# A change to a kernel

A Trainium2 kernel in Tile. Each change is traced through the code before it is run; then its result is given, and at the end why.

## The inputs

From the reference program:

~~~python
D_MODEL = 1024
BATCH = 1
SEQ = 1024
DEPTH = 1
SB_HEADS = 8
SB_HEAD_DIM = 64
SB_WIDTH = SB_HEADS * SB_HEAD_DIM
SB_BLOCK = 128
GLA_HEADS = 4
GLA_DK = 64
GLA_DV = 128
GLA_KW = GLA_HEADS * GLA_DK
GLA_VW = GLA_HEADS * GLA_DV
GLA_RANK = 16
GLA_TAU = 16.0
GLA_CHUNK = 64
D_FF = 2816
CONV_WIDTH = 3
EPS = 1e-6
IN_SIZES = (SB_WIDTH, SB_WIDTH, SB_WIDTH,
            GLA_KW, GLA_KW, GLA_VW, GLA_VW,
            GLA_RANK,
            D_MODEL, D_MODEL)
IN_TOTAL = sum(IN_SIZES)
kernel_name = "hybrid_stickbreak_gla_convffn"
_drawn_inputs = setup_inputs
def setup_inputs(seed: int = 0) -> dict:
    key = jax.random.key(seed)
    ks = jax.random.split(key, 16)
    f32 = jnp.float32
    def nrm(k, shape, scale):
        return jax.random.normal(k, shape, f32) * scale
    return {
        "x": jax.random.normal(ks[0], (BATCH, SEQ, D_MODEL), f32),
        "norm_mix_g": 1.0 + nrm(ks[1], (DEPTH, D_MODEL), 0.02),
        "w_in": nrm(ks[2], (DEPTH, D_MODEL, IN_TOTAL), D_MODEL ** -0.5),
        "b_gate": nrm(ks[3], (DEPTH, 2, D_MODEL), 0.02),
        "w_alpha_up": nrm(ks[4], (DEPTH, GLA_RANK, GLA_KW), GLA_RANK ** -0.5),
        "b_alpha": nrm(ks[5], (DEPTH, GLA_KW), 0.1),
        "gla_norm_g": 1.0 + nrm(ks[6], (DEPTH, GLA_VW), 0.02),
        "w_branch_sb": nrm(ks[7], (DEPTH, SB_WIDTH, D_MODEL), SB_WIDTH ** -0.5),
        "w_branch_gla": nrm(ks[8], (DEPTH, GLA_VW, D_MODEL), GLA_VW ** -0.5),
        "w_out": nrm(ks[9], (DEPTH, D_MODEL, D_MODEL), D_MODEL ** -0.5),
        "norm_ffn_g": 1.0 + nrm(ks[10], (DEPTH, D_MODEL), 0.02),
        "w_ffn_in": nrm(ks[11], (DEPTH, D_MODEL, 2 * D_FF), D_MODEL ** -0.5),
        "conv_w": nrm(ks[12], (DEPTH, CONV_WIDTH, D_FF), CONV_WIDTH ** -0.5),
        "conv_b": nrm(ks[13], (DEPTH, D_FF), 0.01),
        "w_ffn_out": nrm(ks[14], (DEPTH, D_FF, D_MODEL), D_FF ** -0.5),
        "norm_final_g": 1.0 + nrm(ks[15], (D_MODEL,), 0.02),
    }
def setup_inputs(seed=0):
    import zlib
    import numpy as np
    out = dict(_drawn_inputs(seed))
    spreads = {}
    factors = {'norm_mix_g': 3.195,
     'b_gate': 8.0,
     'b_alpha': 3.611,
     'gla_norm_g': 8.0,
     'norm_ffn_g': 11.425,
     'conv_b': 31.669,
     'norm_final_g': 8.188}
    for name, (base, spread) in spreads.items():
        noise = np.random.default_rng([zlib.crc32(name.encode()), seed]).standard_normal(out[name].shape)
        drawn = base * np.exp(spread * noise) if base else spread * noise
        out[name] = __import__('jax').numpy.asarray(drawn.astype(out[name].dtype))
    for name, factor in factors.items():
        out[name] = (out[name] * factor).astype(out[name].dtype)
    return out
~~~

## The kernel

This version passes the check below. Parts that the changes do not touch are left out, as marked.

~~~python
from contextlib import ExitStack
import concourse.bass as bass
import concourse.tile as tile
from concourse import mybir
from concourse.masks import make_identity
from concourse._compat import with_exitstack
F32 = mybir.dt.float32
F32R = mybir.dt.float32r
AF = mybir.ActivationFunctionType
ALU = mybir.AluOpType
PSUM = bass.MemoryType.PSUM
DRAM = bass.MemoryType.DRAM
P = 128
D = 1024
S = 1024
NT = S // P
NK = D // P
HALF = 512
SBH, SBD = 8, 64
GH, GK, GV = 4, 64, 128
RANK = 16
DFF = 2816
NF = DFF // P
EPS = 1e-6
TAU = 16.0
C_SQ, C_SK, C_SV = 0, 512, 1024
C_GQ, C_GK, C_GV, C_GR, C_GA = 1536, 1792, 2048, 2560, 3072
C_GATE = 3088
GROUPS = [(f, min(3, NF - f)) for f in range(0, NF, 3)]
@with_exitstack
def block_kernel(ctx: ExitStack, tc: tile.TileContext, x, norm_mix_g, w_in, b_gate, w_alpha_up, b_alpha,
                 gla_norm_g, w_branch_sb, w_branch_gla, w_out, norm_ffn_g, w_ffn_in, conv_w, conv_b,
                 w_ffn_out, norm_final_g, out):
    nc = tc.nc
    x, out = x[0], out[0]
    w_in, w_alpha_up, w_out = w_in[0], w_alpha_up[0], w_out[0]
    w_branch_sb, w_branch_gla = w_branch_sb[0], w_branch_gla[0]
    w_ffn_in, w_ffn_out = w_ffn_in[0], w_ffn_out[0]
    uid = [0]
    def nm(s):
# ... lines 41 to 48 stand in the diff
    def mul(o, a, b):
        nc.vector.tensor_tensor(out=o, in0=a, in1=b, op=ALU.mult)
    def add(o, a, b):
        nc.vector.tensor_tensor(out=o, in0=a, in1=b, op=ALU.add)
    def split(h, l, src):
        nc.scalar.copy(h, src)
        sub(l, src, h.bitcast(F32))
    ident = cp.tile([P, P], F32, tag="ident", name="ident")
    make_identity(nc, ident)
    ones = cp.tile([P, P], F32, tag="ones", name="ones")
    nc.gpsimd.memset(ones, 1.0)
    eps = cp.tile([P, 1], F32, tag="eps", name="eps")
    nc.gpsimd.memset(eps, EPS)
    def wslab(src, view, shape):
        raw = wp.tile([P, 1024], F32, tag="wraw", name=nm("wraw"))
        nc.sync.dma_start(raw.rearrange(view, **shape), src)
        h = wp.tile([P, 1024], F32R, tag="wh", name=nm("wh"))
        l = wp.tile([P, 1024], F32R, tag="wl", name=nm("wl"))
        split(h, l, raw)
        return h.rearrange(view, **shape), l.rearrange(view, **shape)
    def wcols(w, c0, nk=NK):
        c = 1024 // nk
        return wslab(w[:, c0:c0 + c].rearrange("(k p) c -> p k c", p=P), "p (k c) -> p k c", dict(k=nk))
    def wrows(w, k0, c0):
        return wslab(w[k0 * P:(k0 + 2) * P, c0:c0 + 512].rearrange("(k p) c -> p k c", p=P),
                     "p (k c) -> p k c", dict(k=2))
    vecs = [(b_gate.rearrange("a b (k p) -> (a b k) p", p=P), 16),
            (b_alpha.rearrange("a (k p) -> (a k) p", p=P), 2),
            (gla_norm_g.rearrange("a (k p) -> (a k) p", p=P), 4),
            (conv_w.rearrange("a b (k p) -> (a b k) p", p=P), 3 * NF),
            (conv_b.rearrange("a (k p) -> (a k) p", p=P), NF)]
    NV = sum(n for _, n in vecs)
    V_BG, V_BA, V_GG, V_CW, V_CB = 0, 16, 18, 22, 22 + 3 * NF
# ... lines 82 to 89 stand in the diff
        ss = pool.tile([P, 1], F32, tag="ss", name=nm("ss"), bufs=2)
        nc.scalar.activation(dst, src, AF.Square, accum_out=ss)
        rs = pool.tile([P, 1], F32, tag="rs", name=nm("rs"), bufs=2)
        nc.scalar.activation(rs, ss, AF.Sqrt, bias=eps, scale=1.0 / D)
        ri = pool.tile([P, 1], F32, tag="ri", name=nm("ri"), bufs=2)
        nc.vector.reciprocal(ri, rs)
        nc.vector.scalar_tensor_tensor(out=dst, in0=src, scalar=ri, in1=g, op0=ALU.mult, op1=ALU.mult)
    def turn(src, i, dh, dl):
        for q in range(2):
            pt = bank(*TR)
            for k in range(4):
                nc.tensor.transpose(pt[:, k * P:(k + 1) * P], src[:, (4 * q + k) * P:(4 * q + k + 1) * P], ident)
            pv = pt.rearrange("p (k c) -> p k c", k=4)
            h = dh[:, 4 * q:4 * q + 4, i * P:(i + 1) * P]
            nc.scalar.copy(h, pv)
            sub(dl[:, 4 * q:4 * q + 4, i * P:(i + 1) * P], pv, h.bitcast(F32))
    def fm(wh, wl, rh, rl, nk, half, tag=MM, m=P):
        pt = bank(*tag)
        c = slice(half * HALF, (half + 1) * HALF)
        for k in range(nk):
            for n, (a, b) in enumerate(((wh, rh), (wh, rl), (wl, rh))):
                nc.tensor.matmul(pt, a[:, k, :], b[:, k, c], start=(k == 0 and n == 0), stop=(k == nk - 1 and n == 2))
        return pt
    def tm(lh, ll, slabs, tiles, done):
        nk = 2 * len(slabs)
        pts = [bank(*ALLB[n]) for n in range(len(tiles))]
        for j, mk in enumerate(slabs):
            h, l = mk()
            for n, i in enumerate(tiles):
                for kk in range(2):
                    k = 2 * j + kk
                    t = slice(i * P, (i + 1) * P)
                    for m, (a, b) in enumerate(((lh, h), (lh, l), (ll, h))):
                        nc.tensor.matmul(pts[n], a[:, k, t], b[:, kk, :],
# ... lines 124 to 130 stand in the diff
            xt = st.tile([P, D], F32, tag="xt", name=nm("xt"))
            nc.sync.dma_start(xt, x[i * P:(i + 1) * P, :])
            xn = st.tile([P, D], F32, tag="xn", name=nm("xn"))
            norm_rows(cp, xt, gb, xn, "m")
            turn(xn, i, xh, xl)
        vrow = st.tile([NV, P], F32, tag="vrow", name="vrow", bufs=1)
        r = 0
        for src, n in vecs:
            nc.scalar.dma_start(vrow[r:r + n, :], src)
            r += n
        vcol = cp.tile([P, NV], F32, tag="vcol", name="vcol")
        pt = bank(*PV)
        nc.tensor.transpose(pt[:, 0:NV], vrow, ident[0:NV, 0:NV])
        nc.vector.tensor_copy(vcol, pt[:, 0:NV])
        nbal = cp.tile([P, 2], F32, tag="nbal", name="nbal")
        nc.vector.tensor_scalar(out=nbal, in0=vcol[:, V_BA:V_BA + 2], scalar1=-1.0, scalar2=None, op0=ALU.mult)
    def col(v, i):
        return vcol[:, v + i:v + i + 1]
    osb_d = dp.tile([SBH * SBD, S], F32, tag="osb_d", name="osb_d")
    ogl_d = dp.tile([GH * GV, S], F32, tag="ogl_d", name="ogl_d")
    gate_d = dp.tile([2 * D, S], F32, tag="gate_d", name="gate_d")
    def gate(g):
# ... lines 153 to 162 stand in the diff
            nc.scalar.copy(vt[i][:, :, 0:SBD], pv)
            sub(vt[i][:, :, SBD:P], pv, vt[i][:, :, 0:SBD].bitcast(F32))
        def qk_proj(j):
            t = {n: at.tile([P, S], F32R, tag=n, name=nm(n), bufs=2) for n in ("sq0", "sq1", "kh0", "kh1", "kl")}
            lo, hi = slice(0, 64), slice(64, 128)
            wh, wl = wcols(w_in, C_SQ + j * P)
            for half in range(2):
                c = slice(half * HALF, (half + 1) * HALF)
                pt = fm(wh, wl, xh, xl, NK, half)
                for s_, a, b in (("sq0", lo, hi), ("sq1", hi, lo)):
                    nc.scalar.copy(t[s_][a, c], pt[a])
                    sub(t[s_][b, c], pt[a], t[s_][a, c].bitcast(F32))
            wh, wl = wcols(w_in, C_SK + j * P)
            for half in range(2):
                c = slice(half * HALF, (half + 1) * HALF)
                pt = fm(wh, wl, xh, xl, NK, half)
                for s_, a, b in (("kh0", lo, hi), ("kh1", hi, lo)):
                    nc.scalar.copy(t[s_][a, c], pt[a])
                    nc.scalar.copy(t[s_][b, c], pt[a])
                    sub(t["kl"][a, c], pt[a], t[s_][a, c].bitcast(F32))
            return t
        def attend(j, t):
            for tp in range(NT // 2):
                for e in range(2):
                    sq, kh = t[f"sq{e}"], t[f"kh{e}"]
                    own = slice(e * 64, e * 64 + 64)
                    ng = (2 * tp + 2 + 3) // 4
                    ah = [at.tile([P, 4, 2 * P], F32R, tag="ah", name=nm("ah"), bufs=3) for _ in range(ng)]
                    al = [at.tile([P, 4, 2 * P], F32R, tag="al", name=nm("al"), bufs=3) for _ in range(ng)]
                    for ii in range(2):
                        i = 2 * tp + ii
                        nb = i + 1
                        cuts = [(0, nb)] if nb <= 4 else [(4, nb), (0, 4)]
                        last = None
                        for b0, b1 in cuts:
                            w = (b1 - b0) * P
                            z = bank(*ZZ)
                            cs = slice(b0 * P, b1 * P)
                            ts_ = slice(i * P, (i + 1) * P)
                            nc.tensor.matmul(z[:, 0:w], sq[:, ts_], kh[:, cs], start=True, stop=False)
                            nc.tensor.matmul(z[:, 0:w], sq[own, ts_], t["kl"][own, cs], start=False, stop=True)
                            be = at.tile([P, HALF], F32, tag="be", name=nm("be"), bufs=3)
                            nc.scalar.activation(be[:, 0:w], z[:, 0:w], AF.Sigmoid, scale=SBD ** -0.5)
                            ke = at.tile([P, HALF + 4], F32, tag="ke", name=nm("ke"), bufs=3)
                            nc.scalar.activation(ke[:, 0:w], z[:, 0:w], AF.Sigmoid, scale=-SBD ** -0.5)
# ... lines 208 to 213 left out
                            else:
                                nc.gpsimd.tensor_scalar(out=ke[:, w:w + 1], in0=last[:, 0:1], scalar1=1.0,
                                                        scalar2=0.0, op0=ALU.mult, op1=ALU.add)
                            kr = ke[:, 0:w][:, ::-1]
                            nc.vector.tensor_tensor_scan(out=kr, data0=kr, data1=zero_bc(w),
                                                         initial=ke[:, w:w + 1], op0=ALU.mult, op1=ALU.add)
                            mul(be[:, 0:w], be[:, 0:w], ke[:, 1:w + 1])
                            last = ke
                            g = b0 // 4
                            pt = bank(*TR)
                            for b in range(b0, b1):
                                nc.tensor.transpose(pt[:, (b - b0) * P:(b - b0 + 1) * P],
                                                    be[:, (b - b0) * P:(b - b0 + 1) * P], ident)
                            pv = pt[:, 0:w].rearrange("p (b t) -> p b t", t=P)
                            d = ah[g][:, 0:b1 - b0, ii * P:(ii + 1) * P]
                            nc.scalar.copy(d, pv)
                            sub(al[g][:, 0:b1 - b0, ii * P:(ii + 1) * P], pv, d.bitcast(F32))
                    po = bank(*PV)
                    head = 2 * j + e
                    nb = 2 * tp + 2
                    for b in range(nb):
                        c0 = 0 if b < nb - 1 else P
                        for n, a in enumerate((ah, al)):
                            nc.tensor.matmul(po[:, c0:2 * P], vt[b][:, head, :], a[b // 4][:, b % 4, c0:],
                                             start=(b == 0 and n == 0), stop=(b == nb - 1 and n == 1))
                    ot = at.tile([64, 2 * P], F32, tag="ot", name=nm("ot"), bufs=2)
                    nc.scalar.copy(ot, po[64:128, 0:2 * P])
                    o = at.tile([64, 2 * P], F32, tag="o", name=nm("o"), bufs=2)
                    add(o, po[0:64, 0:2 * P], ot)
                    nc.sync.dma_start(osb_d[head * 64:(head + 1) * 64, tp * 2 * P:(tp + 1) * 2 * P], o)
        zero = cp.tile([P, 1], F32, tag="zero", name="zero")
        nc.gpsimd.memset(zero, 0.0)
        def zero_bc(w):
            return zero.to_broadcast([P, w])
        tm(xh, xl, [lambda k=k: wrows(w_in, 2 * k, C_SV) for k in range(4)], range(NT), v_done)
# ... lines 249 to 260 stand in the diff
        split(aw[:, :, 0:RANK], aw[:, :, RANK:], araw)
        up = gl.tile([2 * RANK, GH * GK], F32, tag="up", name="up")
        nc.sync.dma_start(up[0:RANK, :], w_alpha_up)
        nc.sync.dma_start(up[RANK:, :], w_alpha_up)
        ga = gl.tile([2 * RANK, S], F32, tag="ga", name="ga")
        for half in range(2):
            c = slice(half * HALF, (half + 1) * HALF)
            pt = bank(*MM)
            for k in range(NK):
                for n, b in enumerate((xh, xl)):
                    nc.tensor.matmul(pt[0:2 * RANK], aw[:, k, :], b[:, k, c],
                                     start=(k == 0 and n == 0), stop=(k == NK - 1 and n == 1))
            nc.scalar.copy(ga[:, c], pt[0:2 * RANK])
        def decay(p):
            t1 = gl.tile([P, S], F32, tag="t1", name=nm("t1"))
            t2 = gl.tile([P, S], F32, tag="t2", name=nm("t2"))
            for half in range(2):
                c = slice(half * HALF, (half + 1) * HALF)
                pt = bank(*ZZ)
                nc.tensor.matmul(pt, up[:, p * P:(p + 1) * P], ga[:, c], start=True, stop=True)
                nc.scalar.activation(t1[:, c], pt, AF.Abs, bias=col(V_BA, p))
                nc.scalar.activation(t2[:, c], pt, AF.Relu, bias=nbal[:, p:p + 1], scale=-1.0)
            nc.scalar.activation(t1, t1, AF.Exp, scale=-1.0)
            nc.scalar.activation(t1, t1, AF.Ln, bias=1.0)
            add(t2, t2, t1)
            ncum = gl.tile([P, NT, P], F32, tag="ncum", name=nm("ncum"))
            for n in range(NT):
                nc.vector.tensor_tensor_scan(out=ncum[:, n, :], data0=ones, data1=t2[:, n * P:(n + 1) * P],
                                             initial=0.0, op0=ALU.mult, op1=ALU.add)
            mid, end = ncum[:, :, P // 2 - 1:P // 2], ncum[:, :, P - 1:P]
            dm = gl.tile([P, NT, P], F32, tag="t1", name=nm("dm"))
            de = gl.tile([P, NT, P], F32, tag="t2", name=nm("de"))
            sub(dm, ncum, mid.to_broadcast([P, NT, P]))
            sub(de, ncum, end.to_broadcast([P, NT, P]))
            eq = gl.tile([P, NT, P], F32, tag="eq", name=nm("eq"))
            ek = gl.tile([P, NT, P], F32, tag="ek", name=nm("ek"))
            ee = gl.tile([P, NT, P], F32, tag="ee", name=nm("ee"))
            nc.scalar.activation(eq, dm, AF.Exp, scale=-1.0 / TAU)
            nc.scalar.activation(ek, dm, AF.Exp, scale=1.0 / TAU)
            nc.scalar.activation(ee, de, AF.Exp, scale=1.0 / TAU)
            emid = gl.tile([P, NT], F32, tag="emid", name=nm("emid"), bufs=2)
            eend = gl.tile([P, NT], F32, tag="eend", name=nm("eend"), bufs=2)
            nc.scalar.activation(emid, mid.rearrange("p n o -> p (n o)"), AF.Exp, scale=-1.0 / TAU)
            nc.scalar.activation(eend, end.rearrange("p n o -> p (n o)"), AF.Exp, scale=-1.0 / TAU)
            fl = lambda a: a.rearrange("p n c -> p (n c)")
            return fl(eq), fl(ek), fl(ee), emid, eend
        gv = [gl.tile([P, GH * GV], F32, tag=f"gv{i}", name=f"gv{i}") for i in range(NT)]
        def gv_done(i, pt):
            if i % 2:
                nc.vector.tensor_copy(gv[i], pt)
            else:
                nc.scalar.copy(gv[i], pt)
        def gla_pair(p, dec):
            eq, ek, ee, emid, eend = dec
            qd = gl.tile([P, S], F32, tag="qd", name=nm("qd"))
            ki = gl.tile([P, S], F32, tag="ki", name=nm("ki"))
            ke = gl.tile([P, S], F32, tag="ke", name=nm("ke"))
            wh, wl = wcols(w_in, C_GQ + p * P)
            for half in range(2):
                c = slice(half * HALF, (half + 1) * HALF)
                pt = fm(wh, wl, xh, xl, NK, half)
                nc.vector.scalar_tensor_tensor(out=qd[:, c], in0=pt, scalar=GK ** -0.5, in1=eq[:, c],
                                               op0=ALU.mult, op1=ALU.mult)
            wh, wl = wcols(w_in, C_GK + p * P)
            for half in range(2):
                c = slice(half * HALF, (half + 1) * HALF)
                pt = fm(wh, wl, xh, xl, NK, half)
                mul(ki[:, c], pt, ek[:, c])
                mul(ke[:, c], pt, ee[:, c])
            kt = gl.tile([P, NT, P], F32, tag="kt", name=nm("kt"))
            for q in range(2):
                pt = bank(*TR)
                for n in range(4):
                    i = 4 * q + n
                    nc.tensor.transpose(pt[:, n * P:(n + 1) * P], ke[:, i * P:(i + 1) * P], ident)
                nc.scalar.copy(kt[:, 4 * q:4 * q + 4, :], pt.rearrange("p (n c) -> p n c", n=4))
            sm = gl.tile([P, NT, P], F32, tag="sm", name=nm("sm"))
            st = None
            for n in range(NT - 1):
                pt = bank(*PV)
                nc.tensor.matmul(pt[:, 0:2 * GV], kt[:, n, :], gv[n][:, p * 2 * GV:(p + 1) * 2 * GV],
                                 start=True, stop=True)
                new = gl.tile([P, GV], F32, tag="state", name=nm("state"), bufs=2)
                for e in range(2):
                    r = slice(e * 64, e * 64 + 64)
                    src = pt[r, e * GV:(e + 1) * GV]
                    if st is None:
                        nc.vector.tensor_copy(new[r], src)
                    else:
                        nc.vector.scalar_tensor_tensor(out=new[r], in0=st[r], scalar=eend[r, n:n + 1], in1=src,
                                                       op0=ALU.mult, op1=ALU.add)
                st = new
                nc.gpsimd.tensor_scalar(out=sm[:, n + 1, :], in0=st, scalar1=emid[:, n + 1:n + 2], scalar2=0.0,
                                        op0=ALU.mult, op1=ALU.add)
            for e in range(2):
                h = 2 * p + e
                r = slice(e * 64, e * 64 + 64)
                wh, wl = wcols(w_in, C_GR + h * P)
                rs = gl.tile([P, S], F32, tag="rs", name=nm("rs"))
                for half in range(2):
                    c = slice(half * HALF, (half + 1) * HALF)
                    pt = fm(wh, wl, xh, xl, NK, half)
                    nc.scalar.activation(rs[:, c], pt, AF.Sigmoid)
                    mul(rs[:, c], pt, rs[:, c])
                ot = gl.tile([P, S], F32, tag="ot", name=nm("ot"))
                sq = gl.tile([P, S], F32, tag="sq", name=nm("sq"))
                for half in range(2):
                    c = slice(half * HALF, (half + 1) * HALF)
                    pa = bank(*ZZ)
                    for n in range(4):
                        t = slice((4 * half + n) * P, (4 * half + n + 1) * P)
                        nc.tensor.matmul(pa[:, n * P:(n + 1) * P], ki[r, t], qd[r, t], start=True, stop=True)
                    a = gl.tile([P, 4, P], F32, tag="a", name=nm("a"), bufs=2)
                    nc.scalar.copy(a, pa.rearrange("p (n t) -> p n t", n=4))
                    nc.gpsimd.affine_select(out=a, in_=a, pattern=[[0, 4], [1, P]], compare_op=ALU.is_ge,
                                            fill=0.0, base=0, channel_multiplier=-1)
                    po = bank(*TR)
                    prev = None
                    for n in range(4):
                        i = 4 * half + n
                        t = slice(i * P, (i + 1) * P)
                        d = po[:, n * P:(n + 1) * P]
                        m = nc.tensor.matmul(d, gv[i][:, h * GV:(h + 1) * GV], a[:, n, :], start=True, stop=(i == 0))
                        if prev is not None:
                            after(m, prev)
                        prev = m
                        if i > 0:
                            prev = nc.tensor.matmul(d, sm[r, i, :], qd[r, t], start=False, stop=True)
                    nc.scalar.copy(ot[:, c], po)
                    nc.scalar.activation(sq[:, c], po, AF.Square)
                for half in range(2):
                    c = slice(half * HALF, (half + 1) * HALF)
                    pm = bank(*ZZ)
                    nc.tensor.matmul(pm, ones, sq[:, c], start=True, stop=True)
                    nc.scalar.activation(sq[:, c], pm, AF.Sqrt, bias=eps, scale=1.0 / GV)
                    nc.vector.reciprocal(sq[:, c], sq[:, c])
                    nc.vector.scalar_tensor_tensor(out=ot[:, c], in0=ot[:, c], scalar=col(V_GG, h), in1=sq[:, c],
                                                   op0=ALU.mult, op1=ALU.mult)
                    mul(ot[:, c], ot[:, c], rs[:, c])
                nc.sync.dma_start(ogl_d[h * P:(h + 1) * P, :], ot)
        def after(b, a):
            tc.add_manual_dep(b.ins, a.ins.name,
                              mybir.DependencyInfo(mybir.DependencyClass.NoSync, mybir.DependencyReason.DATA),
                              reason="bank order")
        d0 = decay(0)
# ... lines 406 to 523 stand in the diff
def kernel(**inputs):
    import numpy as _np
    import concourse.bacc as _bacc
    import concourse.tile as _tile
    from concourse import mybir as _mybir
    from concourse.bass_utils import run_bass_kernel_spmd as _run
    nc = _bacc.Bacc("TRN2", target_bir_lowering=False, num_devices=1)
    arrays, args = {}, []
    for name in _INS:
        a = _np.ascontiguousarray(inputs[name])
        arrays[f"in_{name}_dram"] = a
        args.append(nc.dram_tensor(f"in_{name}_dram", a.shape, _mybir.dt.from_np(a.dtype), kind="ExternalInput").ap())
    for i, (shape, dtype) in enumerate(_OUTS):
        dt = _mybir.dt.from_np(_np.dtype(dtype))
        args.append(nc.dram_tensor(f"out_{i}_dram", shape, dt, kind="ExternalOutput").ap())
    with _tile.TileContext(nc) as tc:
        block_kernel(tc, *args)
    r = _run(nc, [arrays], core_ids=[0])
    return r.results[0]["out_0_dram"]
~~~

## The check

Each version is built for the chip and then run in the instruction-level simulator with its race detector on. The run must end, and the outputs must be finite and agree with the reference within bounds. A version can fail by a data race, a semaphore race, a deadlock, NaN or inf, wrong values, a read of memory that it has not written, or a refusal by the build. The simulator fills memory that was never written with NaN and refuses most reads of bytes that still belong to an earlier tile. Tile gives a tile its slot at its first write; tiles of one tag take their slots in the order in which the code first writes them, while other ready work may be reordered; a deadlock over slots is found when the kernel is built.

## Change 1, to the kernel above

~~~diff
--- before.py
+++ after.py
@@ -41,8 +41,6 @@
         uid[0] += 1
         return f"{s}_{uid[0]}"
     cp = ctx.enter_context(tc.tile_pool(name="cp", bufs=1))
-    xp = ctx.enter_context(tc.tile_pool(name="xp", bufs=1))
-    wp = ctx.enter_context(tc.tile_pool(name="wp", bufs=2))
     dp = ctx.enter_context(tc.tile_pool(name="dp", bufs=1, space=DRAM))
     def sub(o, a, b):
         nc.vector.tensor_tensor(out=o, in0=a, in1=b, op=ALU.subtract)
@@ -82,8 +80,11 @@
     ps = ctx.enter_context(tc.tile_pool(name="ps", bufs=1, space=PSUM))
     def bank(tag, n):
         return ps.tile([P, 512], F32, tag=tag, name=nm(tag), bufs=n)
-    MM, ZZ, TR, PV = ("mm", 3), ("zz", 2), ("tr", 2), ("pv", 1)
-    ALLB = [MM, ZZ, TR, MM, ZZ, TR, MM, PV]
+    MM, ZZ, TR, PV = ("mm", 2), ("zz", 2), ("tr", 2), ("pv", 2)
+    ALLB = [MM, ZZ, TR, PV, MM, ZZ, TR, PV]
+    hp = ExitStack()
+    xp = hp.enter_context(tc.tile_pool(name="xp", bufs=1, reuse_waits="tile"))
+    wp = hp.enter_context(tc.tile_pool(name="wp", bufs=2, reuse_waits="tile"))
     xh = xp.tile([P, NK, S], F32R, tag="xh", name="xh_mix")
     xl = xp.tile([P, NK, S], F32R, tag="xl", name="xl_mix")
     def norm_rows(pool, src, g, dst, tag):
@@ -124,7 +125,7 @@
                                          start=(k == 0 and m == 0), stop=(k == nk - 1 and m == 2))
         for n, i in enumerate(tiles):
             done(i, pts[n])
-    with tc.tile_pool(name="st", bufs=3) as st:
+    with tc.tile_pool(name="st", bufs=3, reuse_waits="tile") as st:
         gb = st.tile([P, D], F32, tag="gb", name="gb_mix", bufs=1)
         nc.scalar.dma_start(gb, norm_mix_g.to_broadcast([P, D]))
         for i in range(NT):
@@ -153,10 +154,10 @@
         wh, wl = wcols(w_in, C_GATE + g * P)
         for half in range(2):
             pt = fm(wh, wl, xh, xl, NK, half)
-            sg = cp.tile([P, HALF], F32, tag="sg", name=nm("sg"), bufs=2)
+            sg = xp.tile([P, HALF], F32, tag="sg", name=nm("sg"), bufs=2)
             nc.scalar.activation(sg, pt, AF.Sigmoid, bias=col(V_BG, g))
             nc.sync.dma_start(gate_d[g * P:(g + 1) * P, half * HALF:(half + 1) * HALF], sg)
-    with tc.tile_pool(name="at", bufs=1) as at:
+    with tc.tile_pool(name="at", bufs=1, reuse_waits="tile") as at:
         vt = [at.tile([P, SBH, P], F32R, tag=f"v{i}", name=f"v{i}") for i in range(NT)]
         def v_done(i, pt):
             pv = pt.rearrange("p (h d) -> p h d", h=SBH)
@@ -249,12 +250,11 @@
         t = qk_proj(0)
         for j in range(SBH // 2):
             nxt = qk_proj(j + 1) if j + 1 < SBH // 2 else None
-            if nxt is None:
-                for g in range(3):
-                    gate(g)
+            for g in range(2 * j, 2 * j + 2):
+                gate(g)
             attend(j, t)
             t = nxt
-    with tc.tile_pool(name="gl", bufs=1) as gl:
+    with tc.tile_pool(name="gl", bufs=1, reuse_waits="tile") as gl:
         araw = gl.tile([P, NK, RANK], F32, tag="araw", name="araw")
         nc.sync.dma_start(araw, w_in[:, C_GA:C_GA + RANK].rearrange("(k p) c -> p k c", p=P))
         aw = gl.tile([P, NK, 2 * RANK], F32R, tag="aw", name="aw")
@@ -406,118 +406,229 @@
         tm(xh, xl, [lambda k=k: wrows(w_in, 2 * k, C_GV) for k in range(4)], range(NT), gv_done)
         gla_pair(0, d0)
         gla_pair(1, decay(1))
-        for g in range(3, 16):
+        for g in range(8, 16):
             gate(g)
-    with tc.tile_pool(name="yp", bufs=1) as yp:
-        oh, ol = {}, {}
-        for nme, src in (("sb", osb_d), ("gl", ogl_d)):
-            oh[nme] = yp.tile([P, 4, S], F32R, tag="oh" + nme, name="oh" + nme)
-            ol[nme] = yp.tile([P, 4, S], F32R, tag="ol" + nme, name="ol" + nme)
-            for k in range(4):
-                raw = yp.tile([P, S], F32, tag="oraw", name=nm("oraw"), bufs=2)
-                nc.sync.dma_start(raw, src[k * P:(k + 1) * P, :])
-                split(oh[nme][:, k, :], ol[nme][:, k, :], raw)
-        yh = xp.tile([P, NK, S], F32R, tag="xh", name="yh")
-        yl = xp.tile([P, NK, S], F32R, tag="xl", name="yl")
-        for i2 in range(NK // 2):
-            ws = {"sb": wcols(w_branch_sb, i2 * 256, 4), "gl": wcols(w_branch_gla, i2 * 256, 4)}
-            for ii in range(2):
-                i = 2 * i2 + ii
-                for half in range(2):
-                    c = slice(half * HALF, (half + 1) * HALF)
+    hp.close()
+    qp = ExitStack()
+    qpool = qp.enter_context(tc.tile_pool(name="qp", bufs=1, reuse_waits="tile"))
+    w2 = qp.enter_context(tc.tile_pool(name="w2", bufs=1, reuse_waits="tile"))
+    def quad(tag, n):
+        return [qpool.tile([P, 4, HALF], F32R, tag=tag, name=nm(tag), bufs=n) for _ in range(2)]
+    def piece(src):
+        h = w2.tile([P, HALF], F32R, tag="h2", name=nm("h2"), bufs=9)
+        l = w2.tile([P, HALF], F32R, tag="l2", name=nm("l2"), bufs=9)
+        hv, lv = (a.rearrange("p (k c) -> p k c", k=src.shape[1]) if len(src.shape) == 3 else a for a in (h, l))
+        split(hv, lv, src)
+        return h, l
+    def raw4():
+        return w2.tile([P, 1024], F32, tag="r4", name=nm("r4"), bufs=3)
+    def mac(pt, ops, k, n, first, last):
+        (wh, wl), (rh, rl) = ops
+        for kk in range(k):
+            for m, (a, b) in enumerate(((wh, rh), (wh, rl), (wl, rh))):
+                nc.tensor.matmul(pt, a(kk), b(kk), start=first and kk == 0 and m == 0,
+                                 stop=last and kk == k - 1 and m == 2)
+    AA, BB, CC, DD = ("mm", 2), ("zz", 2), ("tr", 2), ("pv", 2)
+    qa = {}
+    h_d = dp.tile([S, D], F32, tag="h_d", name="h_d")
+    with tc.tile_pool(name="mid", bufs=1, reuse_waits="tile") as mid:
+        gf = mid.tile([P, D], F32, tag="gf", name="gf")
+        nc.scalar.dma_start(gf, norm_ffn_g.to_broadcast([P, D]))
+        yq = {}
+        def merge(th):
+            o = {}
+            for b, src in enumerate((osb_d, ogl_d)):
+                o[b] = quad("qk", 6)
+                for k in range(4):
+                    raw = mid.tile([P, HALF], F32, tag="oraw", name=nm("oraw"), bufs=2)
+                    nc.sync.dma_start(raw, src[k * P:(k + 1) * P, th * HALF:(th + 1) * HALF])
+                    split(o[b][0][:, k, :], o[b][1][:, k, :], raw)
+            for i2 in range(NK // 2):
+                raws = []
+                for w in (w_branch_sb, w_branch_gla):
+                    raw = raw4().rearrange("p (k c) -> p k c", k=4)
+                    nc.sync.dma_start(raw, w[:, i2 * 256:(i2 + 1) * 256].rearrange("(k p) c -> p k c", p=P))
+                    raws.append(raw)
+                for ii in range(2):
+                    i = 2 * i2 + ii
+                    if i % 4 == 0:
+                        yq[th, i // 4] = quad("qs", 8)
                     y = []
-                    for b, nme in enumerate(("sb", "gl")):
-                        wh, wl = (a[:, :, ii * P:(ii + 1) * P] for a in ws[nme])
-                        sg = yp.tile([P, HALF], F32, tag="sgr", name=nm("sgr"), bufs=4)
+                    for b in range(2):
+                        sg = mid.tile([P, HALF], F32, tag="sgr", name=nm("sgr"), bufs=3)
                         g = b * NK + i
-                        nc.sync.dma_start(sg, gate_d[g * P:(g + 1) * P, c])
-                        pt = fm(wh, wl, oh[nme], ol[nme], 4, half)
+                        nc.sync.dma_start(sg, gate_d[g * P:(g + 1) * P, th * HALF:(th + 1) * HALF])
+                        h, l = piece(raws[b][:, :, ii * P:(ii + 1) * P])
+                        pt = bank(*(AA if b == 0 else BB))
+                        mac(pt, ([lambda k, a=a: a[:, k * P:(k + 1) * P] for a in (h, l)],
+                                 [lambda k, a=a: a[:, k, :] for a in o[b]]), 4, HALF, True, True)
                         mul(sg, pt, sg)
                         y.append(sg)
-                    nc.gpsimd.tensor_tensor(out=y[0], in0=y[0], in1=y[1], op=ALU.add)
-                    split(yh[:, i, c], yl[:, i, c], y[0])
-    with tc.tile_pool(name="ff", bufs=1) as ff:
-        hr = [ff.tile([P, D], F32, tag=f"hr{i}", name=f"hr{i}") for i in range(NT)]
-        gf = ff.tile([P, D], F32, tag="gb", name="gb_ffn")
-        nc.sync.dma_start(gf, norm_ffn_g.to_broadcast([P, D]))
-        for i in range(NT):
-            nc.sync.dma_start(hr[i], x[i * P:(i + 1) * P, :])
+                    add(y[0], y[0], y[1])
+                    yh, yl = yq[th, i // 4]
+                    split(yh[:, i % 4, :], yl[:, i % 4, :], y[0])
+        def project(th):
+            hr = {}
+            for i in range(4 * th, 4 * th + 4):
+                hr[i] = mid.tile([P, D], F32, tag="hr", name=nm("hr"), bufs=4)
+                nc.sync.dma_start(hr[i], x[i * P:(i + 1) * P, :])
+            if th == 0:
+                qa["11"], qa["12"] = quad("qk", 6), quad("qk", 6)
+            else:
+                qa["22"] = quad("qk", 6)
+                qa["s1"], qa["s2"], qa["s3"], qa["s4"] = (quad("qs", 8) for _ in range(4))
+            for dh in range(2):
+                c = slice(dh * HALF, (dh + 1) * HALF)
+                ws = []
+                for k in range(0, NK, 2):
+                    raw = raw4().rearrange("p (k c) -> p k c", k=2)
+                    nc.sync.dma_start(raw, w_out[k * P:(k + 2) * P, c].rearrange("(k p) c -> p k c", p=P))
+                    ws += [piece(raw[:, 0, :]), piece(raw[:, 1, :])]
+                for n, i in enumerate(range(4 * th, 4 * th + 4)):
+                    t = slice(n * P, (n + 1) * P)
+                    pt = bank(*(AA if n % 2 == 0 else BB))
+                    for k in range(NK):
+                        yh, yl = yq[th, k // 4]
+                        for m, (a, b) in enumerate(((yh, ws[k][0]), (yh, ws[k][1]), (yl, ws[k][0]))):
+                            nc.tensor.matmul(pt, a[:, k % 4, t], b, start=(k == 0 and m == 0),
+                                             stop=(k == NK - 1 and m == 2))
+                    add(hr[i][:, c], pt, hr[i][:, c])
+                    if dh == 1:
+                        finish(th, i, hr[i])
+        def finish(th, i, hr):
+            nc.sync.dma_start(h_d[i * P:(i + 1) * P, :], hr)
+            hn = mid.tile([P, D], F32, tag="hn", name=nm("hn"), bufs=1)
+            norm_rows(cp, hr, gf, hn, "f")
+            n = i % 4
+            t = slice(n * P, (n + 1) * P)
+            raw = []
+            for q in range(2):
+                pt = bank(*(CC if q == 0 else DD))
+                for k in range(4):
+                    nc.tensor.transpose(pt[:, k * P:(k + 1) * P], hn[:, (4 * q + k) * P:(4 * q + k + 1) * P], ident)
+                pv = pt.rearrange("p (k c) -> p k c", k=4)
+                if th == 0:
+                    h, l = qa["11" if q == 0 else "12"]
+                    split(h[:, :, t], l[:, :, t], pv)
+                else:
+                    r = mid.tile([P, 4, P], F32, tag=f"a2{q}", name=nm("a2"), bufs=1)
+                    nc.scalar.copy(r, pv)
+                    raw.append(r)
+            if th == 1:
+                a21, a22 = raw
+                s = [mid.tile([P, 4, P], F32, tag=f"s{j}", name=nm("s"), bufs=1) for j in range(4)]
+                (a11h, a11l), (a12h, a12l) = ((a[:, :, t].bitcast(F32) for a in qa[n_]) for n_ in ("11", "12"))
+                h, l = qa["22"]
+                split(h[:, :, t], l[:, :, t], a22)
+                add(s[0], a21, a22)
+                g = nc.gpsimd.tensor_tensor
+                sub(s[2], a11h, a21)
+                add(s[2], s[2], a11l)
+                sub(s[1], a22, s[2])
+                sub(s[3], a12h, s[1])
+                add(s[3], s[3], a12l)
+                for j in (1, 0, 2, 3):
+                    h, l = qa[f"s{j + 1}"]
+                    split(h[:, :, t], l[:, :, t], s[j])
+        merge(0)
+        merge(1)
+        project(0)
+        project(1)
+    act_d = dp.tile([DFF, S], F32, tag="act_d", name="act_d")
+    with tc.tile_pool(name="ff", bufs=1, reuse_waits="tile") as ff:
+        def half2(tag, n=2):
+            return ff.tile([P, HALF], F32, tag=tag, name=nm(tag), bufs=n)
+        turnstile = [0]
+        for f in range(NF):
+            ra, rg = raw4(), raw4()
+            for r, c0 in ((ra, f * P), (rg, DFF + f * P)):
+                nc.sync.dma_start(r.rearrange("p (k c) -> p k c", k=NK),
+                                  w_ffn_in[:, c0:c0 + P].rearrange("(k p) c -> p k c", p=P))
+            b11, b21, b12, b22 = ra[:, :HALF], ra[:, HALF:], rg[:, :HALF], rg[:, HALF:]
+            p11 = piece(b11)
+            t1 = half2("t", 4)
+            sub(t1, b12, b11)
+            t2 = half2("t", 4)
+            sub(t2, b22, t1)
+            p2 = piece(t2)
+            p1 = piece(t1)
+            t3 = half2("t", 4)
+            sub(t3, b22, b12)
+            p3 = piece(t3)
+            t4 = half2("t", 4)
+            sub(t4, b21, t2)
+            p4 = piece(t4)
+            p21, p22 = piece(b21), piece(b22)
+            def prod(w, a):
+                turnstile[0] += 1
+                pt = bank(*(AA, BB, CC, DD)[turnstile[0] % 4])
+                mac(pt, ([lambda k, v=v: v[:, k * P:(k + 1) * P] for v in w],
+                         [lambda k, v=v: v[:, k, :] for v in qa[a]]), 4, HALF, True, True)
+                return pt
+            av = ff.tile([P, S + 2], F32, tag="av", name=nm("av"), bufs=1)
+            nc.gpsimd.memset(av[:, 0:2], 0.0)
+            cv = ff.tile([P, S], F32, tag="cv", name=nm("cv"), bufs=2)
+            c, u, g2 = half2("c", 2), half2("u", 2), half2("g2", 2)
+            nc.scalar.copy(c, prod(p11, "11"))
+            add(u, prod(p2, "s2"), c)
+            add(g2, prod(p3, "s3"), u)
+            add(av[:, 2 + HALF:], prod(p4, "22"), g2)
+            pt = prod(p1, "s1")
+            add(g2, pt, g2)
+            add(u, pt, u)
+            add(av[:, 2:2 + HALF], prod(p21, "12"), c)
+            add(u, prod(p22, "s4"), u)
+            nc.scalar.activation(cv, av[:, 0:S], AF.Identity, scale=col(V_CW, f), bias=col(V_CB, f))
+            for i in (1, 2):
+                nc.vector.scalar_tensor_tensor(out=cv, in0=av[:, i:i + S], scalar=col(V_CW, i * NF + f), in1=cv,
+                                               op0=ALU.mult, op1=ALU.add)
+            nc.scalar.activation(cv, cv, AF.Gelu_apprx_tanh)
+            mul(cv[:, :HALF], cv[:, :HALF], u)
+            mul(cv[:, HALF:], cv[:, HALF:], g2)
+            nc.sync.dma_start(act_d[f * P:(f + 1) * P, :], cv)
+    qp.close()
+    with tc.tile_pool(name="fo", bufs=1, reuse_waits="tile") as fo:
+        gfin = fo.tile([P, D], F32, tag="gb", name="gb_fin")
+        nc.scalar.dma_start(gfin, norm_final_g[None, :].to_broadcast([P, D]))
+        KT = 9
         for th in range(2):
             tiles = range(4 * th, 4 * th + 4)
-            pts = {}
-            for n, i in enumerate(tiles):
+            hr = {}
+            for i in tiles:
+                hr[i] = fo.tile([P, D], F32, tag="hr", name=nm("hr"), bufs=4)
+                nc.scalar.dma_start(hr[i], h_d[i * P:(i + 1) * P, :])
+            pts = {(i, dh): bank(*(AA, BB, CC, DD)[2 * (i % 2) + dh]) for i in tiles for dh in range(2)}
+            ops = []
+            def rank(f, i):
+                w, a = ops[f]
+                t = slice((i % 4) * P, (i % 4 + 1) * P)
                 for dh in range(2):
-                    pts[i, dh] = bank(*ALLB[2 * n + dh])
-            for k in range(NK):
-                raw_h, raw_l = wslab(w_out[k * P:(k + 1) * P, :], "p (o c) -> p o c", dict(o=2))
-                for i in tiles:
-                    t = slice(i * P, (i + 1) * P)
-                    for dh in range(2):
-                        for m, (a, b) in enumerate(((yh, raw_h), (yh, raw_l), (yl, raw_h))):
-                            nc.tensor.matmul(pts[i, dh], a[:, k, t], b[:, dh, :],
-                                             start=(k == 0 and m == 0), stop=(k == NK - 1 and m == 2))
+                    c = slice(dh * HALF, (dh + 1) * HALF)
+                    for m, (x_, y_) in enumerate(((0, 0), (0, 1), (1, 0))):
+                        nc.tensor.matmul(pts[i, dh], a[x_][:, t], w[y_][:, c], start=(f == 0 and m == 0),
+                                         stop=(f == NF - 1 and m == 2))
+            for f in range(NF):
+                raw = fo.tile([P, D], F32, tag="wraw", name=nm("wraw"), bufs=3)
+                nc.sync.dma_start(raw, w_ffn_out[f * P:(f + 1) * P, :])
+                ar = fo.tile([P, HALF], F32, tag="araw", name=nm("araw"), bufs=3)
+                nc.sync.dma_start(ar, act_d[f * P:(f + 1) * P, th * HALF:(th + 1) * HALF])
+                w = [fo.tile([P, D], F32R, tag=f"w{j}", name=nm("w"), bufs=12) for j in range(2)]
+                a = [fo.tile([P, HALF], F32R, tag=f"a{j}", name=nm("a"), bufs=12) for j in range(2)]
+                split(*a, ar)
+                split(*w, raw)
+                ops.append((w, a))
+                if f < NF - KT:
+                    for i in tiles:
+                        rank(f, i)
             for i in tiles:
+                for f in range(NF - KT, NF):
+                    rank(f, i)
                 for dh in range(2):
                     c = slice(dh * HALF, (dh + 1) * HALF)
                     add(hr[i][:, c], pts[i, dh], hr[i][:, c])
-        hh = xp.tile([P, NK, S], F32R, tag="xh", name="hh")
-        hl = xp.tile([P, NK, S], F32R, tag="xl", name="hl")
-        for i in range(NT):
-            hn = ff.tile([P, D], F32, tag="hn", name=nm("hn"), bufs=1)
-            norm_rows(cp, hr[i], gf, hn, "f")
-            turn(hn, i, hh, hl)
-        gfin = ff.tile([P, D], F32, tag="gb", name="gb_fin")
-        nc.sync.dma_start(gfin, norm_final_g[None, :].to_broadcast([P, D]))
-        for f0, nf in GROUPS:
-            ah, al = [], []
-            for f in range(f0, f0 + nf):
-                wh, wl = wcols(w_ffn_in, f * P)
-                av = ff.tile([P, S + 2], F32, tag="av", name=nm("av"), bufs=1)
-                nc.gpsimd.memset(av[:, 0:2], 0.0)
-                for half in range(2):
-                    pt = fm(wh, wl, hh, hl, NK, half)
-                    nc.scalar.copy(av[:, 2 + half * HALF:2 + (half + 1) * HALF], pt)
-                cv = ff.tile([P, S], F32, tag="cv", name=nm("cv"), bufs=1)
-                nc.vector.tensor_scalar(out=cv, in0=av[:, 0:S], scalar1=col(V_CW, f), scalar2=col(V_CB, f),
-                                        op0=ALU.mult, op1=ALU.add)
-                for i in (1, 2):
-                    nc.vector.scalar_tensor_tensor(out=cv, in0=av[:, i:i + S], scalar=col(V_CW, i * NF + f), in1=cv,
-                                                   op0=ALU.mult, op1=ALU.add)
-                nc.scalar.activation(cv, cv, AF.Gelu_apprx_tanh)
-                wh, wl = wcols(w_ffn_in, DFF + f * P)
-                h = ff.tile([P, S], F32R, tag="ah", name=nm("ah"), bufs=5)
-                l = ff.tile([P, S], F32R, tag="al", name=nm("al"), bufs=5)
-                for half in range(2):
-                    c = slice(half * HALF, (half + 1) * HALF)
-                    pt = fm(wh, wl, hh, hl, NK, half)
-                    mul(cv[:, c], pt, cv[:, c])
-                    split(h[:, c], l[:, c], cv[:, c])
-                ah.append(h)
-                al.append(l)
-            wos = []
-            for f in range(f0, f0 + nf):
-                raw = wp.tile([P, D], F32, tag="wraw", name=nm("woraw"))
-                nc.sync.dma_start(raw, w_ffn_out[f * P:(f + 1) * P, :])
-                h = ff.tile([P, D], F32R, tag="woh", name=nm("woh"), bufs=3)
-                l = ff.tile([P, D], F32R, tag="wol", name=nm("wol"), bufs=3)
-                split(h, l, raw)
-                wos.append((h, l))
-            last = f0 + nf == NF
-            for i in range(NT):
-                t = slice(i * P, (i + 1) * P)
-                for dh in range(2):
-                    c = slice(dh * HALF, (dh + 1) * HALF)
-                    pt = bank(*(ZZ if dh == 0 else TR))
-                    for n in range(nf):
-                        h, l = wos[n]
-                        for m, (a, b) in enumerate(((ah[n], h), (ah[n], l), (al[n], h))):
-                            nc.tensor.matmul(pt, a[:, t], b[:, c], start=(n == 0 and m == 0),
-                                             stop=(n == nf - 1 and m == 2))
-                    add(hr[i][:, c], pt, hr[i][:, c])
-                if last:
-                    hn = ff.tile([P, D], F32, tag="hn", name=nm("fin"), bufs=1)
-                    norm_rows(cp, hr[i], gfin, hn, "o")
-                    nc.sync.dma_start(out[i * P:(i + 1) * P, :], hn)
+                o = fo.tile([P, D], F32, tag="o", name=nm("o"), bufs=2)
+                norm_rows(cp, hr[i], gfin, o, "o")
+                nc.sync.dma_start(out[i * P:(i + 1) * P, :], o)
 _INS = ["x", "norm_mix_g", "w_in", "b_gate", "w_alpha_up", "b_alpha", "gla_norm_g", "w_branch_sb", "w_branch_gla",
         "w_out", "norm_ffn_g", "w_ffn_in", "conv_w", "conv_b", "w_ffn_out", "norm_final_g"]
 _OUTS = [((1, S, D), "float32")]
~~~

### Trace

1. Hunks in order.
   - `xp`/`wp` leave the head of the stack.
   - PSUM tags become mm/zz/tr/pv at 2 each, with a new `ALLB`. `xp` and `wp` reopen in `hp` after `ps`.
   - `st`, `at` and `gl` get `reuse_waits="tile"`.
   - `sg` moves from `cp` to `xp`.
   - Gates run two per `j`, then 8..15.
   - The tail is rewritten. `hp.close()` is followed by `qp` (tags qk 6, qs 8, h2/l2 9, r4 3). `mid` holds merge and project, `ff` a seven-product block multiply, and `fo` the output product. New DRAM tiles are `h_d` and `act_d`.

2. PSUM. The tags total 2+2+2+2 = 8 banks. `tm` takes eight tiles through `ALLB`, two per tag. In `fo`, even `i` use AA/BB and odd `i` use CC/DD, so four tiles with two halves make two per tag again. No two open groups share a bank, so the zero region, which the Trainium skill's PSUM page gives as a whole bank, cannot cut across groups. The pair of matmuls in `attend` and the `after` chain are unchanged.

3. Gates. j=0 does 0,1; j=3 does 6,7; `range(8, 16)` does the rest. All 16 blocks of `gate_d` are written before `merge` reads rows `g = b * NK + i`, from 0 to 15. `gate` uses `xp`, which is open until `hp.close()`.

4. Does `mid` fit? This is close, so bytes per partition are added.
   - qk: 6×8192 = 49152. qs: 8×8192 = 65536. h2 and l2: 18×2048 = 36864. r4: 3×4096 = 12288. Sum: 163840.
   - `mid`: gf 4096, oraw 4096, sgr 6144, hr 16384, hn 4096, a20/a21 4096, s0..s3 8192. Sum: 47104.
   - `cp`: ident 512, ones 512, vcol 110×4 = 440 padded to 448, and eps, zero and nbal at 32 each = 96. ss/rs/ri at two slots each = 192. Sum: 1760.
   - Total: 212704. The Trainium skill's SBUF page gives about 208 KiB usable; about 212,800 bytes is taken here. It fits by only about 100 bytes, and moving `sg` out of `cp` is what makes the room.

5. Other phases. With `at`: xp 69632, wp 24576, at about 112 KiB, cp 1760: about 206 KiB, the same contents as before with `sg` moved. In bytes, `at` is v 32768, q/k 40960, ah/al 24576, be 6144, ke 3×2080 = 6240, ot/o 4096 = 114784; the sum is 210752, below about 212,800. `ff` adds about 32 KiB to 160 KiB. `fo`: 4096+16384+12288+6144+98304+49152+8192 = 194560, plus cp.

6. qk slots. A quad takes two, so three quads are live at most. merge(0) takes two, merge(1) two more as the first ones release, and project(0) writes "11" and "12" after the `o` reads. project(1) writes "22". The three A quads then live through `ff`: exactly six slots.

7. qs slots, the sharpest question. yq[0,0], yq[0,1], yq[1,0] and yq[1,1] fill all eight. `finish(1, 4)` writes s2, s1, s3, s4 while matmuls of tiles 5..7 in dh=1 still read yq[1,*]. Is that a cycle? s2 and s1 take yq[0,*], free after project(0). s3 waits until tile 7's matmuls have read yq[1,0]. Those matmuls need the eight `ws` pieces, already loaded, plus AA/BB banks, which `add(hr[i][:, c], pt, hr[i][:, c])` frees. `hr` has four slots, one per tile. None of this needs s3.
   Held back meanwhile are tile 4's scratch s[2], tile 5's s[2], tile 6's `r` copy and the CC/DD banks of 6 and 7. Transposes of 6 reuse tile 4's banks, already evacuated to `r`. Matmuls and adds stay ready and can be scheduled ahead of the blocked splits. No cycle follows.

8. h2/l2 slots. project holds 8 of 9; dh=1 pieces wait only on dh=0 matmuls. In `ff` there are seven per f; the next trip's third waits on p11 of the earlier trip, already consumable. r4 holds three with two in use per trip. "t" has four for t1..t4.

9. `finish` arithmetic. S1=a21+a22; s[2]=a11h−a21+a11l=S3; s[1]=a22−S3=S2; s[3]=a12−S2=S4. The nested generator's inner `qa[n_]` is evaluated when each inner generator is made, so "11" and "12" bind correctly.

10. Products in `ff`. T1=B12−B11, T2=B22−T1, T3=B22−B12, t4=B21−T2.
   - `c`=A11B11; `u`=c+S2T2; `g2`=u+S3T3.
   - Second half of `av` = g2 + A22(B21−T2), which is C21.
   - S1T1 is added to both, so g2=C22. `av` first half = c + A12B21 = C11. `u` plus S4B22 = C12.
   Halves of the up and gate columns and the two token halves match `cv[:, :HALF]` with u and the rest with g2. Each sum still uses the three high/low matmuls, so cancellation costs only small rounding.

11. Operands. Each vector add has one PSUM input. The ACTIVATE with `scale=col(...)`, `bias=col(...)` is legal, as the Trainium skill's ScalarE page allows [128,1] pointers for both. `av[:, 0:2]` is set by GpSimd in SBUF; the two halves fill 2..1025 before the convolution reads. The `piece` shapes agree: [P,4,128] is seen as k=4, and [P,512] stays flat.

12. `fo`. Ranks 0..12 run over four tiles at once, and 13..21 are kept for per-tile finishing: nine live of twelve slots. For th=1, f=0..2 take the three spare slots and later ones wait on th=0 reads. Start is at f=0, stop at f=21; every rank is issued once per tile. `hr` holds x plus the mixing result from `h_d`, written in `finish`. Accesses to `h_d` and `act_d` are tracked DRAM tiles.

13. Pool closing. `mid` and `ff` nest inside `qp`, and `st`, `at`, `gl` inside `hp`: last opened, first closed. The meaning of `reuse_waits="tile"` is not printed. It replaces no wait visible in the text.

14. Weighing. The riskiest access is the first write of s3/s4 over yq[1,*]; it closes because the remaining matmuls need only `ws` and the banks freed by the `hr` adds. The margin of about 100 bytes in `mid` is next. No fault was reached, so the forecast is a pass.

Verdict before the run: it passes the check (chance of passing: 83 in 100).

### Result

The version passed the check.

## Why change 1 passed

A near version deadlocked:

~~~text
DeadlockException: Deadlock detected!
Tile sgr_1194_6565 (needed by I-6566, InstDMACopy from kernel.py::460) is waiting for a slot of tag 'sgr' of pool 'mid' (bufs=3); all of that tag's slots are held by sgr_1182_6502, sgr_1186_6522, sgr_1190_6545.
Tile oraw_1176_6488 (needed by I-6489, InstDMACopy from kernel.py::444) is waiting for a slot of tag 'oraw' of pool 'mid' (bufs=2); all of that tag's slots are held by oraw_1174_6480, oraw_1175_6484.
Tile qk_1172_6478 (needed by I-6482, InstTensorCopy from kernel.py::52) is waiting for a slot of tag 'qk' of pool 'qp' (bufs=6); all of that tag's slots are held by qk_1090_6076, qk_1091_6077, qk_1092_6078, qk_1093_6079, qk_1166_6460, qk_1167_6461.
[cut]
~~~

From that version to this one (the hunks that bear on the fault; 2 others are left out):

~~~diff
--- before.py
+++ after.py
@@ -532,6 +532,6 @@
                     split(h[:, :, t], l[:, :, t], s[j])
         merge(0)
+        merge(1)
         project(0)
-        merge(1)
         project(1)
     act_d = dp.tile([DFF, S], F32, tag="act_d", name="act_d")
~~~

The place that decides is tag `qk` of `qpool`, six slots. `quad` makes two tiles. Each `merge` needs two quads at once (four slots), because each output block multiplies both branches. `qa["11"]`, `qa["12"]` and `qa["22"]` are read in the `ff` products, so they hold their slots once written.

In the printed order, `merge(0)` and `merge(1)` come first. Their four slots each are temporary: the last matmuls of each merge release its own, so `merge(1)` gets its second quad as `merge(0)` ends. `project(0)` then pins four and `project(1)` the last two: exactly six.

The near version ran `project(0)` before `merge(1)`. Four slots were pinned, two remained, and `merge(1)` needed four. The message matches. `qk_1090` to `qk_1093` are likely "11" and "12"; `qk_1166` and `qk_1167` are the first quad of `merge(1)`; `qk_1172` is likely the high tile of its second quad. The numbering fits: four `oraw` names lie between 1167 and 1172. The `oraw` wait follows because splits into the second quad cannot run; the `sgr` wait likely follows from second-branch products that cannot run.

The rule comes from the code's buffer counts and the message: a slot is freed only after its tile's last use, here its last reader. Here the last readers of "11" and "12" come after `merge(1)`. Keeping `merge(1)` before `project(0)` is what closes it.

On a chip. No chip run of this version is shown, and a pass in the simulator leaves that open.

The trace in hindsight. The forecast was right. Step 6 decided it: the temporary quads of both merges end before the A quads fill all six slots, though it did not test the other call order. The recount gives 212704 bytes in the `mid` phase, about 100 below the usable space of about 212,800, 210752 with `at`, and 194560 for `fo` without `cp`. Step 14 ranked the `qs` reuse in `project(1)` as riskiest; the printed part of the near version's message names `qk`, not `qs`. The pass settles the doubts about `qs` slots, the space margin and `reuse_waits="tile"` for the build and simulator only; step 13 left that option's meaning open.

To carry over. When one pool tag serves both short-lived operands and results kept for a later phase, count its slots at each call in program order: a stage needing several temporary tiles at once must find them free beside every kept tile already written.
